# A change to a kernel

A Trainium2 kernel in raw Bass. Each change is traced through the code before it is run; then its result is given, and at the end why.

## The inputs

From the reference program:

~~~python
D_MODEL = 1024
BATCH = 1
SEQ = 1024
DEPTH = 2
DEC_BATCH = 8
DEC_SEQ = 8
PAST_LEN = 4096
PAGE_SIZE = 128
HEAD_DIM = 64
NSA_HEADS = 12
NSA_KV_HEADS = 2
NSA_GROUP = NSA_HEADS // NSA_KV_HEADS
NSA_WIDTH = NSA_HEADS * HEAD_DIM
NSA_KV_WIDTH = NSA_KV_HEADS * HEAD_DIM
CMP_BLOCK = 64
CMP_HIDDEN = 128
SLC_BLOCK = CMP_BLOCK
SLC_TOPN = 16
WINDOW = 512
Q_CHUNK = 64
FORCED_SCORE = 1e4
XATTN_HEADS = 4
XATTN_WIDTH = XATTN_HEADS * HEAD_DIM
N_MEM = 256
POOL_WINDOWS = (2, 4, 8, 16)
POOL_GROUPS = len(POOL_WINDOWS)
POOL_GROUP_DIM = 192
POOL_WIDTH = POOL_GROUPS * POOL_GROUP_DIM
POOL_STATE = max(POOL_WINDOWS) - 1
MIX_WIDTH = NSA_WIDTH + XATTN_WIDTH
NSA_IN_WIDTH = NSA_WIDTH + 6 * NSA_KV_WIDTH + 3 * NSA_HEADS + XATTN_WIDTH
POOL_IN_WIDTH = POOL_WIDTH + XATTN_WIDTH
D_FF = 2816
CONV_WIDTH = 3
REL_BUCKETS = 32
REL_MAX_DIST = 128
N_NSA_LAYERS = (DEPTH + 1) // 2
N_POOL_LAYERS = DEPTH // 2
EPS = 1e-6
NEG_INF = -1e30
kernel_name = 'nsa_pool_hybrid_decode_step'
~~~

The reference program's inputs, by name, type and shape:

~~~text
x_prompt: float32 [1, 1024, 1024]
x_sample: float32 [8, 8, 1024]
cache_nsa_kv: float32 [1, 320, 128, 4, 2, 64]
cache_nsa_win: float32 [1, 8, 512, 2, 2, 64]
cache_mem_kv: float32 [2, 8, 256, 2, 4, 64]
state_pool: float32 [1, 8, 15, 768]
state_ffn_conv: float32 [2, 8, 2, 5632]
page_table: int32 [8, 32]
mem_prompt: float32 [1, 256, 1024]
rel_bias: float32 [32, 12]
g_mix: float32 [2, 1024]
g_mem: float32 [2, 1024]
g_ffn: float32 [2, 1024]
w_in_nsa: float32 [1, 1024, 1828]
q_gain_nsa: float32 [1, 64]
k_gain_nsa: float32 [1, 64]
cmp_pos: float32 [1, 2, 64, 64]
cmp_w1: float32 [1, 2, 64, 64, 128]
cmp_b1: float32 [1, 2, 128]
cmp_w2: float32 [1, 2, 128, 64]
cmp_b2: float32 [1, 2, 64]
w_in_pool: float32 [1, 1024, 1024]
w_pool_grp: float32 [1, 4, 192, 192]
pool_scale: float32 [1, 768]
w_mem_kv: float32 [2, 1024, 512]
xq_gain: float32 [2, 64]
xk_gain: float32 [2, 64]
w_out: float32 [2, 1024, 1024]
w_up: float32 [2, 1024, 5632]
conv_w: float32 [2, 3, 5632]
conv_b: float32 [2, 5632]
w_down: float32 [2, 2816, 1024]
~~~

## The kernel

This version passes the check below. Parts that the changes do not touch are left out, as marked.

~~~python
from contextlib import ExitStack
import math
import numpy as np
import concourse.bass as bass
from concourse import mybir
F32 = mybir.dt.float32
F32R = mybir.dt.float32r
I32 = mybir.dt.int32
ALU = mybir.AluOpType
ACT = mybir.ActivationFunctionType
X = mybir.AxisListType.X
P = 128
# ... lines 13 to 17 left out
TE = SEQ + TS
T = TE + 4
# ... lines 20 to 24 left out
G, R = 2, 6
# ... lines 26 to 50 left out
NT = ((0, 512), (512, 512), (1024, T - 1024))
CUTS = 3
CUT = T // CUTS
Z_Q, Z_KS, Z_KW, Z_XQ, Z_KC, Z_VC, Z_VS, Z_VW, Z_GATE = 0, 6, 7, 8, 10, 11, 12, 13, 14
NZ = 15
NORMED = 10
WHOLE = NORMED + 2
# ... lines 58 to 81 left out
        self.nc, self.ctx, self.ins, self.outs = nc, ctx, ins, outs
        self.made, self.at = 0, {}
        self.sems_of, self.sems = None, []
        self.cleared = []
    def sb(self, ctx, name, shape, dtype=F32):
        self.made += 1
        t = ctx.enter_context(self.nc.sbuf_tensor(f"{name}_{self.made}", shape, dtype))
        self.at[t.name] = self.nc.sbuf_base - 4 * math.prod(shape[1:])
        return t
# ... lines 91 to 96 left out
    def sem(self, ctx, name):
        if self.sems_of is not ctx:
            self.sems_of, self.sems = ctx, []
            ctx.callback(self.retire, self.sems)
        self.made += 1
        self.sems.append(self.nc.alloc_semaphore(f"{name}_{self.made}"))
        return self.sems[-1]
# ... lines 104 to 120 left out
def bank_set(k, s):
    return k.ps[:, 3 * s:3 * s + 3, :].rearrange("p b n -> p (b n)")[:, 0:T]
# ... lines 123 to 159 left out
class Scaled:
    def __init__(self, k, ctx, x, out, gain, room, loaded=None):
# ... lines 162 to 172 left out
    def act(self, act, between=lambda i: None):
        for i in range(KC):
            if self.loaded and i % 2 == 0:
                act.wait_ge(self.loaded[i // 2], 16)
            act.activation(self.out[0][:, i, :], self.x[:, i, :], ACT.Copy, scale=self.gain[:, i:i + 1]).then_inc(self.rounded, 1)
# ... lines 178 to 183 left out
        for done, cols, src, after in ((self.tail_rooted, slice(SEQ, T), self.tail(), self.tail_summed),
# ... lines 185 to 188 left out
    def tail(self):
        return self.k.ps[:, 2, 0:T - SEQ]
    def body(self):
        return self.k.ps[:, 6:8, :].rearrange("p b n -> p (b n)")
    def dve(self, dve, between=lambda i: None):
        for i in range(KC):
            dve.wait_ge(self.rounded, i + 1)
            dve.scalar_tensor_tensor(out=self.out[1][:, i, :], in0=self.x[:, i, :], scalar=self.gain[:, i:i + 1],
                                     in1=self.out[0][:, i, :].bitcast(F32), op0=ALU.mult, op1=ALU.subtract).then_inc(self.split, 1)
# ... lines 198 to 210 left out
    def pe(self, pe):
        ones = self.k.cst["ones"][:, :]
        pe.wait_ge(self.added, KC)
        pe.matmul(self.tail(), ones, self.acc[:, SEQ:T], start=True, stop=True).then_inc(self.tail_summed, 1)
# ... lines 215 to 225 left out
class Split:
# ... lines 227 to 230 left out
    def act(self, act):
        for rows, i in self.chunks:
            act.activation(self.out[0][0:rows, i, :], self.src[0:rows, i, :], ACT.Copy).then_inc(self.rounded, 1)
    def dve(self, dve):
        for n, (rows, i) in enumerate(self.chunks):
            dve.wait_ge(self.rounded, n + 1)
            dve.tensor_tensor(self.out[1][0:rows, i, :], self.src[0:rows, i, :], self.out[0][0:rows, i, :].bitcast(F32),
                              ALU.subtract).then_inc(self.split, 1)
# ... lines 239 to 242 left out
class Weights:
    def __init__(self, k, ctx, name, cols, over=None):
# ... lines 245 to 263 left out
    def part(self, k, pool, t, j, s, cols):
# ... lines 265 to 269 left out
        pool.tensor_tensor(low, whole, high.bitcast(F32), ALU.subtract).then_inc(self.split, 1)
# ... lines 271 to 279 left out
        only = only or range(len(terms))
# ... lines 281 to 300 left out
def project(k, name, w, w_src, n, terms, make_tokens, read, following=(), late_load=None, next_w=None):
    cols = len(terms) * P
    with ExitStack() as ctx:
        taken = k.sem(ctx, name + "_taken")
# ... lines 305 to 340 left out
        def _(pe):
# ... lines 342 to 344 left out
            def multiply(m, j, s):
                ready = (lambda i: tokens.wait_chunk(pe, i)) if isinstance(m, int) and m == 0 else None
                pe.wait_ge(taken, m + 1)
# ... lines 348 to 353 left out
        def _(dve):
            dve.sem_inc(taken, 2)
            tokens.dve(dve)
            def take(m, j, s):
                w.wait_product(dve, m)
                read(dve, m, s).then_inc(taken, 1)
# ... lines 360 to 368 left out
def first_stage(k, ctx, w, x, x_loaded, parts, z, gain):
# ... lines 370 to 374 left out
    top = NZ * T // 8 * 8 - 2 * wide
# ... lines 376 to 419 left out
    taken = k.sem(ctx, "w_in0_taken")
# ... lines 421 to 466 left out
    def _(pool):
        w.start_pool(pool)
        for layer in range(2):
            pool.wait_ge(w_rounded, 2 * layer + 2)
            pool.tensor_tensor(w_low[layer][:, half(1), :], mem_w[:, half(1), :], w_high[layer][:, half(1), :].bitcast(F32),
                               ALU.subtract).then_inc(w_split[1], 1)
        pairs(pool, NZ, lambda m, j, s: w.part(k, pool, m, j, s, cols))
        tokens.wait_summed(pool)
        pool.memset(z[:, 0:NZ, TE:T], 0.0)
    @block.tensor
    def _(pe):
# ... lines 478 to 516 left out
        def multiply(m, j, s):
            ready = (lambda i: tokens.wait_chunk(pe, i)) if isinstance(m, int) and m == 0 else None
            pe.wait_ge(taken, m + 1)
# ... lines 520 to 523 left out
        def sums():
            pe.wait_ge(taken, 3)
# ... lines 526 to 529 left out
    def _(act):
# ... lines 531 to 534 left out
        def round_memory(layer, h):
            for i in range(h * HALF, (h + 1) * HALF):
                act.activation(mem_high[layer][:, i, :], mem[:, i, :], ACT.Copy, scale=c["g_mem"][:, layer, i:i + 1]).then_inc(mem_rounded, 1)
        def round_weights(layer, h):
            act.wait_ge(w_loaded[2 * layer + h], 16)
            act.activation(w_high[layer][:, half(h), :], mem_w[:, half(h), :], ACT.Copy).then_inc(w_rounded, 1)
# ... lines 541 to 575 left out
    def _(dve):
        def split_memory(layer, h):
            for i in range(h * HALF, (h + 1) * HALF):
                dve.wait_ge(mem_rounded, layer * KC + i + 1)
                dve.scalar_tensor_tensor(out=mem_low[layer][:, i, :], in0=mem[:, i, :], scalar=c["g_mem"][:, layer, i:i + 1],
                                         in1=mem_high[layer][:, i, :].bitcast(F32), op0=ALU.mult, op1=ALU.subtract).then_inc(mem_split, 1)
        def split_weights(layer):
            dve.wait_ge(w_rounded, 2 * layer + 1)
            dve.tensor_tensor(w_low[layer][:, half(0), :], mem_w[:, half(0), :], w_high[layer][:, half(0), :].bitcast(F32),
                              ALU.subtract).then_inc(w_split[0], 1)
# ... lines 586 to 599 left out
        dve.sem_inc(taken, 2)
# ... lines 601 to 606 left out
        dve.reciprocal(rms_token[:, :], rms_token[:, :])
        split_memory(1, 0)
        split_memory(1, 1)
        split_weights(1)
        dve.drain()
        scale(0)
        dve.wait_ge(w_split[1], 2)
        def between(i):
            if i == KC - 3:
                dve.wait_ge(row_ready, 1)
                dve.tensor_copy(row[:, :], row_bank).then_inc(row_copied, 1)
            if i == KC - 1:
                scale(1)
                finish(0)
        tokens.dve(dve, between)
        def take(m, j, s):
            w.wait_product(dve, m)
            for zm, r, banks in with_banks(k, s, z[:, m, :], tokens.rms):
                if isinstance(m, int) and m < 2:
                    last = dve.tensor_copy(zm, banks)
                else:
                    last = dve.tensor_tensor(zm, banks, r, ALU.mult)
            last.then_inc(taken, 1)
        def scale_first():
            finish(1)
            tokens.invert(dve)
            for m in range(2):
                dve.tensor_tensor(z[:, m, 0:TE], z[:, m, 0:TE], tokens.rms[:, 0:TE], ALU.mult)
        pairs(dve, NZ, take, scale_first)
    w.finish_stage(NZ, ())
def front(k, z, zs, spare, comp_k, comp_v, w1, gates):
    nc, c = k.nc, k.cst
    HN = 2 * NORMED
    OWN = NCP // 2
    QP = PAGES * 2 * G
    QO = OWN * 2 * G
    WIDE = QP + QO
    names = HEADS + COMPRESSION
    QB = 4
    units = [(m, a, cols) for m in range(NORMED) for a, cols in NT]
    SPREAD_IN = 15
    with ExitStack() as ctx:
        for name in names:
            c[name] = k.sb(ctx, name, CONSTANTS[name])
        row_len = 2 * L2 * G * 2
        rows = [spare[:, :, :].rearrange("p a n -> p (a n)")[:, 0:(PAGES + 1) * row_len].rearrange("p (a n) -> p a n", a=PAGES + 1),
# ... lines 653 to 661 stand in the diff
        sq, rms = (rows[0][:, 4 * x:4 * x + 4, :].rearrange("p a n -> p (a n)")[:, 0:B * NCS + NCP] for x in range(2))
        clamped = k.sem(ctx, "page_table_clamped")
        attention_loaded = k.sem(ctx, "attention_constants_loaded")
        gates_on = k.sem(ctx, "gates_sigmoid")
        gates_turned = k.sem(ctx, "gates_turned")
        gates_copied = k.sem(ctx, "gates_copied")
        near_loaded = k.sem(ctx, "near_bias_loaded")
        values_turned = k.sem(ctx, "values_turned")
        values_copied = k.sem(ctx, "values_copied")
        c_loaded = k.sem(ctx, "front_constants_loaded")
        heads_loaded = k.sem(ctx, "head_constants_loaded")
        tables = k.sem(ctx, "tables_ready")
        w_loaded = k.sem(ctx, "cmp_weights_loaded")
        rows_loaded = [k.sem(ctx, f"cmp_rows_loaded{s}") for s in range(2)]
        head_squared = k.sem(ctx, "head_squared")
        head_summed = k.sem(ctx, "head_summed")
        head_rooted = k.sem(ctx, "head_rooted")
        head_inverted = k.sem(ctx, "head_inverted")
# ... lines 680 to 685 stand in the diff
        hidden = k.sem(ctx, "cmp_hidden_summed")
        bias_ready = k.sem(ctx, "cmp_bias_ready")
        active = k.sem(ctx, "cmp_activated")
        mapped = k.sem(ctx, "cmp_mapped")
        finished = k.sem(ctx, "cmp_finished")
        own_moved = k.sem(ctx, "cmp_own_moved")
        own_written = k.sem(ctx, "cmp_own_written")
        squared = k.sem(ctx, "cmp_squared")
        summed = k.sem(ctx, "cmp_squares_summed")
        rooted = k.sem(ctx, "cmp_rooted")
        block = ctx.enter_context(nc.Block())
        head_sums = k.ps[0:HN, 4:4 + CUTS, 0:CUT]
        key_sums = k.ps[:, 4:6, :].rearrange("p b n -> p (b n)")[:, 0:B * NCS + NCP]
        def pages_of(b):
            return PAGES + (1 if b == 0 else OWN if b == B - 1 else 0)
        def hidden_bank(b, kv, cols):
            return k.ps[:, b % 2, kv * WIDE:kv * WIDE + cols]
        def mapped_keys(b, n):
            return k.ps[:, 2 + b % 2, 0:n]
        def mapped_values(b, n):
            return k.ps[0:n, 2 + b % 2, P:2 * P]
        def key_cols(b):
            return slice(b * NCS, b * NCS + (NCS if b < B else NCP))
        @block.sync
        def _(sp):
            for name in HEADS:
                sp.dma_start(c[name][:], k.ins[name]).then_inc(heads_loaded, 16)
            for kv in range(2):
                sp.dma_start(w1[:, kv, :, :], k.ins["cmp_w1"][:, kv, :, :]).then_inc(w_loaded, 16)
            for name in COMPRESSION:
                sp.dma_start(c[name][:], k.ins[name]).then_inc(c_loaded, 16)
            sp.wait_ge(clamped, 1)
            for b in range(B):
                if b >= 2:
                    sp.wait_ge(hidden, b - 1)
                load_some_pages(k, sp, mybir.EngineType.SP, b, 0, PAGES // 2, k.ins["cmp_pages"], rows[b % 2], rows_loaded[b % 2])
            for name in ATTENTION:
                sp.dma_start(c[name][:], k.ins[name]).then_inc(attention_loaded, 16)
            sp.wait_ge(hidden, B)
            load_near_bias(k, sp, near_loaded)
# ... lines 726 to 733 stand in the diff
            pool.wait_ge(attention_loaded, 16 * len(ATTENTION))
            pool.wait_ge(near_loaded, 16)
            pool.memset(k.block_bias, NEG)
            pool.drain()
            pool.tensor_tensor(k.edge_bias, k.near_bias[:, :, 0:1].broadcast_to([P, H, P]),
                               c["edge_mask"][:, :].rearrange("p (h n) -> p h n", h=1).broadcast_to([P, H, P]), ALU.add)
            pool.tensor_copy(k.block_bias[:, :, 14:18], k.near_bias[:, :, CB - 1:256:CB])
            pool.tensor_copy(k.block_bias[:, :, 0:14], k.near_bias[:, :, 0:1].broadcast_to([P, H, 14]))
            pool.drain().then_inc(tables, 1)
        @block.tensor
        def _(pe):
            pe.wait_ge(heads_loaded, 16 * len(HEADS))
            for m in range(NORMED):
                pe.wait_ge(head_squared, m + 1)
                for cut in range(CUTS):
                    last = pe.matmul(head_sums[:, cut, :], c["head_pick"][:, m, :], head_sq[:, m % 2, cut * CUT:(cut + 1) * CUT],
                                     start=m == 0, stop=m == NORMED - 1)
                last.then_inc(head_summed, 1)
            def spread_tile(m):
                for u in range(m * len(NT), (m + 1) * len(NT)):
                    _, a, cols = units[u]
                    if u >= 3:
                        pe.wait_ge(normed, u - 2)
                    for part in range(2):
                        last = pe.matmul(k.ps[:, 4 + u % 3, 0:cols], spread_w[:, m, :], rstd_parts[:, part, a:a + cols],
                                         start=part == 0, stop=part == 1)
                    last.then_inc(spread, 1)
            def hidden_layer(b, between=()):
                cols = pages_of(b) * 2 * G
                pe.wait_ge(rows_loaded[b % 2], (b // 2 + 1) * (16 * PAGES))
                if b >= 2:
                    pe.wait_ge(active, b - 1)
                todo = list(between)
                for kv in range(2):
                    for l2 in range(L2):
                        view = rows[b % 2][:, 0:pages_of(b), :].rearrange("p a (k l c) -> p k l a c", k=2, l=L2)[:, kv, l2, :, :]
                        last = pe.matmul(hidden_bank(b, kv, cols), w1[:, kv, l2, :], view, start=l2 == 0, stop=l2 == L2 - 1)
                        if todo and l2 % 12 == 11:
                            spread_tile(todo.pop(0))
                last.then_inc(hidden, 1)
                for m in todo:
                    spread_tile(m)
            def second(b):
                pe.wait_ge(active, min(b, B - 1) + 1)
                if b >= 2:
# ... lines 779 to 806 left out
            pe.wait_ge(w_loaded, 32)
            pe.wait_ge(pos_placed, 1)
            hidden_layer(0)
            pe.wait_ge(gates_on, 1)
            for t in range(QT):
                last = pe.transpose(k.ps[:, 2 + 5 * (t // 4), (t % 4) * P:(t % 4 + 1) * P], z[:, Z_GATE, t * P:(t + 1) * P], c["ident"][:, :])
            last.then_inc(gates_turned, 1)
            pe.wait_ge(spread_rounded, 1)
            for b in range(1, B):
                if b == 1:
                    pe.wait_ge(head_split, 1)
                if b == B - 1:
                    pe.wait_ge(own_written, 2 * G)
                hidden_layer(b, range((b - 1) * 5, b * 5) if b < 3 else ())
                if 3 <= b < 3 + 2 * G:
                    own_move(b - 3)
                if b == 1:
                    pe.wait_ge(gates_copied, 1)
                second(b - 1)
            turn_values(0)
            turn_values(1)
            second(B - 1)
            turn_values(2)
            turn_values(3)
            second(B)
            pe.wait_ge(squared, 1)
            for a, w in ((0, B * NCS), (B * NCS, NCP)):
                last = pe.matmul(key_sums[:, a:a + w], c["halves"][:, :], sq[:, a:a + w], start=True, stop=True)
            last.then_inc(summed, 1)
        @block.vector
        def _(dve):
            table = c["page_table"][:, :]
            dve.tensor_scalar(table, table, 0, k.n_pages - 1, ALU.max, ALU.min).then_inc(clamped, 1)
            dve.wait_ge(c_loaded, 16 * len(COMPRESSION))
            dve.tensor_copy(rows[0][:, PAGES, :].rearrange("p (n c) -> p n c", c=2 * G),
                            c["cmp_pos"][:, :, :].rearrange("p k (l o) -> p (k l) o", o=1).broadcast_to([P, 2 * L2, 2 * G])).then_inc(pos_placed, 1)
            dve.wait_ge(head_rooted, 1)
            dve.reciprocal(head_rstd, head_rstd).then_inc(head_inverted, 1)
            dve.wait_ge(hidden, 1)
            dve.tensor_tensor(bias[:, 0:2], k.ps[:, 0, 0:2 * WIDE].rearrange("p (k n) -> p k n", k=2)[:, :, QP],
                              c["cmp_b1"][:, :], ALU.add).then_inc(bias_ready, 1)
            dve.wait_ge(gates_turned, 1)
            for half in range(2):
                turned_gates = k.ps[:, 2 + 5 * half, :].rearrange("p (t n) -> p t n", t=QB)
                for branch, j in enumerate((1, 2, 0)):
                    last = dve.tensor_copy(gates[:, QB * half:QB * half + QB, :, :, branch].rearrange("p t r g -> p t g r"),
# ... lines 853 to 859 stand in the diff
                dve.scalar_tensor_tensor(out=z[:, m, a:a + cols], in0=z[:, m, a:a + cols], scalar=c["gains"][:, m:m + 1],
                                         in1=k.ps[:, 4 + u % 3, 0:cols], op0=ALU.mult, op1=ALU.mult).then_inc(normed, 1)
            def finish(b):
                n = NCS if b < B else NCP
                dve.wait_ge(mapped, b + 1)
                dve.tensor_scalar(kc[:, key_cols(b)], mapped_keys(b, n), c["cmp_b2k"][:, 0:1], None, ALU.add)
                dve.tensor_tensor(comp_v[0:n, b, :], mapped_values(b, n), c["cmp_b2v"][0:n, :], ALU.add).then_inc(finished, 1)
            for b in range(1, B):
                if b < 3:
                    for u in range((b - 1) * SPREAD_IN, b * SPREAD_IN):
                        scale(u)
                elif b < 3 + 2 * G:
                    kv, g = (b - 3) // G, (b - 3) % G
                    ov = rows[1][:, PAGES:PAGES + OWN, :].rearrange("p a (k l g c) -> p k g l a c", k=2, l=L2, g=G)[:, kv, g, :, :, :]
                    dve.wait_ge(own_moved, b - 2)
                    dve.tensor_copy(ov, k.ps[:, 7, :].rearrange("p (a c l) -> p l a c", l=L2, c=2)).then_inc(own_written, 1)
                finish(b - 1)
            def copy_values(i):
                dve.wait_ge(hidden, B)
                dve.wait_ge(values_turned, i + 1)
                dve.tensor_copy(k.vals[:, i // 2, 4 * (i % 2):4 * (i % 2) + 4, :],
                                k.ps[:, 6 + i % 2, :].rearrange("p (t n) -> p t n", t=4)).then_inc(values_copied, 1)
            copy_values(0)
            copy_values(1)
            finish(B - 1)
            finish(B)
            dve.drain()
            dve.tensor_tensor(sq[:, :], kc[:, :], kc[:, :], ALU.mult).then_inc(squared, 1)
            copy_values(2)
            copy_values(3)
            dve.wait_ge(rooted, 1)
            dve.reciprocal(rms[:, :], rms[:, :])
            dve.drain()
            for b in (slice(0, B), slice(B, B + 1)):
                n = NCS if b.start == 0 else NCP
                at = slice(0, B * NCS) if b.start == 0 else key_cols(B)
                dve.scalar_tensor_tensor(out=comp_k[:, b, 0:n], in0=kc[:, at].rearrange("p (b n) -> p b n", n=n), scalar=c["gains"][:, Z_KS:Z_KS + 1],
                                         in1=rms[:, at].rearrange("p (b n) -> p b n", n=n), op0=ALU.mult, op1=ALU.mult)
        @block.scalar
        def _(act):
            def load_half(b, a=PAGES // 2, e=PAGES):
                load_some_pages(k, act, mybir.EngineType.Activation, b, a, e, k.ins["cmp_pages"], rows[b % 2], rows_loaded[b % 2])
            for m in range(NORMED):
                if m >= 2:
                    act.wait_ge(head_summed, m - 1)
                act.activation(head_sq[:, m % 2, :], z[:, m, :], ACT.Square).then_inc(head_squared, 1)
                if m == 1:
                    act.wait_ge(clamped, 1)
                if 1 <= m <= 8:
                    at = PAGES // 2 + (m - 1) % 4 * 4
                    load_half((m - 1) // 4, at, at + 4)
            act.wait_ge(head_summed, NORMED)
# ... lines 912 to 918 stand in the diff
                act.wait_ge(hidden, b + 1)
                if b >= 2:
                    act.wait_ge(mapped, b - 1)
                for kv in range(2):
                    last = act.activation(hid[:, b % 2, kv, 0:cols].rearrange("p (g a c) -> p a g c", g=G, c=2),
                                          hidden_bank(b, kv, cols).rearrange("p (a g c) -> p a g c", g=G, c=2), ACT.Gelu_apprx_tanh, bias=bias[:, kv:kv + 1])
                last.then_inc(active, 1)
                if b + 2 < B:
                    load_half(b + 2)
            act.wait_ge(summed, 1)
            act.activation(rms[:, :], key_sums, ACT.Sqrt, bias=c["norm_bias"][:, Z_KS:Z_KS + 1],
                           scale=c["norm_scale"][:, Z_KS:Z_KS + 1]).then_inc(rooted, 1)
def prompt_attention(k, z, gates, area, comp_k, comp_v, mix):
    nc, c = k.nc, k.cst
    WK = WINDOW + P
    CUTW = 3 * P
    NEAR = 2 * P
    SMALL = 4 * P
    RING = 3
    PERIODS = [(i, x) for i in range(R) for x in range(QT // 2)]
# ... lines 939 to 944 stand in the diff
        sel_small = k.sb(ctx, "logits_selected_small", [P, RING, G, SMALL])
        win_small = k.sb(ctx, "logits_window_small", [P, RING, G, SMALL])
        sel_large = k.sb(ctx, "logits_selected_large", [P, RING - 1, G, SEQ])
        win_large = k.sb(ctx, "logits_window_large", [P, RING - 1, G, WK])
        lc = k.sb(ctx, "logits_blocks", [P, 2 * RING, G, NCP])
        mx = k.sb(ctx, "maxima", [P, 2 * RING, G * 3, 3])
        nmx = k.sb(ctx, "negated_maxima", [P, 2 * RING, G * 3])
        sums = k.sb(ctx, "sums", [P, 2 * RING, G * 3])
        coef = k.sb(ctx, "coefficients", [P, 2 * RING, G * 3])
        pt = k.sb(ctx, "probs_turned", [P, 4, 512])
        third = z[:, Z_KC:Z_GATE, :].rearrange("p a n -> p (a n)")
        third_sel = third[:, 0:G * SEQ].rearrange("p (g n) -> p g n", g=G)
        third_win = third[:, G * SEQ:G * (SEQ + WK)].rearrange("p (g n) -> p g n", g=G)
        rows_stored = k.sem(ctx, "rows_stored")
        stored = k.sem(ctx, "windows_stored")
        tails_loaded = k.sem(ctx, "bias_tails_loaded")
        scored = k.sem(ctx, "scored")
        taken = k.sem(ctx, "scores_taken")
        biased = k.sem(ctx, "biased")
        exped = k.sem(ctx, "exped")
        scaled = k.sem(ctx, "probs_scaled")
        turned = k.sem(ctx, "turned")
        copied = k.sem(ctx, "turned_copied")
        valued = k.sem(ctx, "valued")
        placed = k.sem(ctx, "outputs_placed")
        block = ctx.enter_context(nc.Block())
        def slot(u):
            return u // 2 % RING * 2 + u % 2
        def selected(u):
            s = u // 2 % RING
            if u % 2 == 0:
                return sel_small[:, s, :, :]
            return sel_large[:, s, :, :] if s < RING - 1 else third_sel
        def window(u):
            s = u // 2 % RING
            if u % 2 == 0:
                return win_small[:, s, :, :]
            return win_large[:, s, :, :] if s < RING - 1 else third_win
        def widths(u):
            w = (units[u][1] + 1) * P
            return w, w if u % 2 == 0 else WK
        def group_list(u):
            t = units[u][1]
            first = 0 if u % 2 == 0 else t - 4
            every = [("s", y * P, y) for y in range(t + 1)]
            every += [("w", (y - first) * P, y) for y in range(first, t + 1)]
            every += [("c", 0, 0)]
            return [(u, every[y:y + 2]) for y in range(0, len(every), 2)]
        groups, ends = [], []
        for u in range(UN):
            groups += group_list(u)
            ends.append(len(groups))
        NGR = len(groups)
        NB = -(-NGR // 2)
        places = {}
        starts = [0] + [2 * ((ends[2 * p + 1] - 1) // 2) - 1 for p in range(NP)]
        for f in range(AHEAD, PHASES):
            places.setdefault(f - AHEAD, []).append((1, f))
        starts[0] = PHASES - AHEAD
        for p in range(NP - 2):
# ... lines 1005 to 1017 stand in the diff
            for q in range(L):
                sp.dma_start(k.row_tail[q:ROWS:L, :], k.row_dram[0, :, P - 1 - q:P - 1 - q + TAIL]).then_inc(tails_loaded, 16)
                sp.dma_start(k.row_far[q:ROWS:L, :], k.row_dram[0, :, 0:2]).then_inc(tails_loaded, 16)
            for dst, src in ((k.outs["win_k"][:, :, 0:WINDOW - L], k.ins["win_k"][:, :, L:WINDOW]),
                             (k.outs["win_v"][:, 0:WINDOW - L, :], k.ins["win_v"][:, L:WINDOW, :])):
                sp.dma_start(dst, src).then_inc(stored, 16)
            sp.wait_ge(stored, 2 * 16)
        @block.gpsimd
        def _(pool):
            pool.memset(mix[:, :, TE:T], 0.0)
        @block.tensor
        def _(pe):
# ... lines 1030 to 1037 stand in the diff
                t, keys = ((large, [(Z_KW, first, first + CUTW)]), (small, [(Z_KS, 0, (small + 1) * P)]),
                           (small, [(Z_KW, 0, (small + 1) * P)]), (large, [(Z_KS, 0, wl - 512)]),
                           (large, [(Z_KS, wl - 512, wl)]), (large, [(Z_KW, first + CUTW, first + WK)]))[f]
                for tile, a, e in keys:
                    for g in range(G):
                        d = group_rows(g)
                        last = pe.matmul(bank(at, g)[:, 0:e - a], z[d, i, t * P:(t + 1) * P], z[d, tile, a:e], start=True, stop=True)
                if f in (0, 5):
                    n, t = (CUTW, small) if f == 0 else (WK - CUTW, large)
                    for g in range(G):
                        d = group_rows(g)
                        last = pe.matmul(bank(at, g)[:, n:n + NCP], z[d, i, t * P:(t + 1) * P], comp_k[d, B, 0:NCP], start=True, stop=True)
                last.then_inc(scored, 1)
            def turn(a):
                if a >= NGR:
                    return
# ... lines 1054 to 1061 stand in the diff
                        at_col = (2 * y + g) * P
                        last = pe.transpose(turned_bank(a)[0:w, at_col:at_col + P], src[:, g, col:col + w], c["ident"][:, :])
                last.then_inc(turned, 1)
            def values(a):
                if a >= NGR:
                    return
                u, group = groups[a]
                pe.wait_ge(copied, a + 1)
                first = a == 0 or groups[a - 1][0] != u
                if first and u >= 2:
                    pe.wait_ge(placed, u - 1)
                for y, (what, _, tile) in enumerate(group):
                    for g in range(G):
                        d = group_rows(g)
                        w, v = {"s": (P, k.vals[:, 0, tile, d]), "w": (P, k.vals[:, 1, tile, d]), "c": (NCP, comp_v[0:NCP, B, d])}[what]
                        last = pe.matmul(out(u)[d, :], v, pt[0:w, a % 4, (2 * y + g) * P:(2 * y + g + 1) * P],
                                         start=first and y == 0, stop=what == "c")
                if group[-1][0] == "c":
                    last.then_inc(valued, 1)
            for p, f in [(0, f) for f in range(PHASES)] + [(1, f) for f in range(AHEAD)]:
                score(p, f)
            for j in range(-1, NB):
                if j >= 0:
                    for p, f in places.get(2 * j, ()):
                        score(p, f)
                turn(2 * j + 2)
                turn(2 * j + 3)
                if j >= 0:
                    for p, f in places.get(2 * j + 1, ()):
                        score(p, f)
                    values(2 * j)
                    values(2 * j + 1)
        @block.vector
        def _(dve):
            dve.memset(mx[:], LOWEST)
            dve.drain()
            def near(h):
                return k.near_bias[:, h, :]
            def far(h, n):
                return k.near_bias[:, h, 0:1].broadcast_to([P, n])
            def take(dst, src, bias, u, which, x):
                return dve.tensor_tensor_reduce(dst, src, bias, 1.0, LOWEST, ALU.add, ALU.max, mx[:, slot(u), which, x:x + 1])
            def causal(u, at, dst, g, branch):
                w = widths(u)[0]
                n = min(w, NEAR)
                h = units[u][0] + g * R
# ... lines 1108 to 1123 left out
            def phase(p, f):
# ... lines 1125 to 1135 left out
                for g in range(G):
# ... lines 1137 to 1154 left out
                    last.then_inc(taken, 1)
# ... lines 1156 to 1205 left out
        def _(act):
# ... lines 1207 to 1225 left out
            def copy(a):
# ... lines 1227 to 1229 left out
                for rows, first, end in ((P, 0, full), (NCP, full, len(group) * 2 * P)):
                    if first < end:
                        last = act.activation(pt[0:rows, a % 4, first:end], turned_bank(a)[0:rows, first:end], ACT.Copy)
                last.then_inc(copied, 1)
            def place(u):
                i, t = units[u]
                act.wait_ge(valued, u + 1)
                act.activation(mix[:, i, t * P:(t + 1) * P], out(u), ACT.Copy).then_inc(placed, 1)
# ... lines 1238 to 1282 left out
def sample_attention(k, octx, zs, comp_k, comp_v, mix, past, spare, past_spare, first, following):
# ... lines 1284 to 1296 left out
    with ExitStack() as ctx:
# ... lines 1298 to 1351 left out
        taken = k.sem(ctx, "scores_taken")
# ... lines 1353 to 1358 left out
        copied = [k.sem(ctx, f"turned_copied{x}") for x in range(2)]
# ... lines 1360 to 1387 left out
        def _(pe):
# ... lines 1389 to 1424 left out
            def score(b, u):
                s = b % BUFFERS
                at = b * NS + u
                if at >= 3:
                    pe.wait_ge(taken, at - 2)
# ... lines 1430 to 1433 left out
            def turn(b, n):
# ... lines 1435 to 1439 left out
                pe.wait_ge(copied[at % 2], at // 2) if at >= 2 else None
# ... lines 1441 to 1444 left out
            def values(b, n):
# ... lines 1446 to 1449 left out
                pe.wait_ge(copied[at % 2], at // 2 + 1)
# ... lines 1451 to 1488 left out
        def copy(eng, b, n):
# ... lines 1490 to 1493 left out
            for rows, a, e in ((P, 0, full), (L, full, len(group))):
                if a < e:
                    dst = pt[0:rows, at % 3, a:e, :]
                    src = k.ps[0:rows, 4 + at % 2, a * ROWS:e * ROWS].rearrange("p (a n) -> p a n", a=e - a)
                    last = eng.activation(dst, src, ACT.Copy) if eng is nc.scalar else eng.tensor_copy(dst, src)
            last.then_inc(copied[at % 2], 1)
        @block.scalar
        def _(act):
# ... lines 1502 to 1504 left out
            for x in range(4):
                last = act.activation(newv[:, 2 * x:2 * x + 2, :, :], k.ps[0:L, 4 + x, :].rearrange("p (b v n) -> p b v n", b=2, v=2), ACT.Copy)
            last.then_inc(newv_copied, 1)
            act.wait_ge(blocks_turned, 1)
            for x in range(2):
                last = act.activation(lct[:, 4 * x:4 * x + 4, :], k.ps[0:NCS, 3 * x, 0:4 * ROWS].rearrange("p (b n) -> p b n", b=4), ACT.Copy)
# ... lines 1511 to 1541 left out
        def _(dve):
# ... lines 1543 to 1558 left out
            dve.tensor_tensor(lc[:, :, :], lc[:, :, :], mm[:, :].rearrange("p (b o) -> p b o", o=1).broadcast_to([ROWS, B, NCS]),
                              ALU.subtract).then_inc(blocks_lowered, 1)
# ... lines 1561 to 1600 left out
            def take(b, u):
# ... lines 1602 to 1604 left out
                if u == 0:
                    dve.tensor_tensor_reduce(lw[0:ROWS, b % 2, 0:WINDOW], bank, k.row_window[:, 0:WINDOW], 1.0, LOWEST, ALU.add, ALU.max,
                                             lw[0:ROWS, b % 2, WIN:WIN + 1]).then_inc(taken, 1)
# ... lines 1608 to 1619 left out
                last.then_inc(taken, 1)
# ... lines 1621 to 1665 left out
def memory_attention(k, layer, xq, mix_out, past=None, ahead=0, reload=None):
# ... lines 1667 to 1669 left out
    with ExitStack() as ctx:
# ... lines 1671 to 1836 left out
        def _(act):
            def place(n):
                act.wait_ge(back, n + 1)
                if n < QT:
                    last = act.activation(mix_out[:, :, n * P:(n + 1) * P], k.ps[:, BACK, 0:2 * P].rearrange("p (c n) -> p c n", c=2), ACT.Copy)
                else:
                    for h in range(XH):
# ... lines 1844 to 1846 left out
                        last = act.activation(samples(mix_out[rows, h // 2, :])[:, b0:b0 + NB4, :], src, ACT.Copy)
# ... lines 1848 to 1860 left out
            def copy_second(n):
# ... lines 1862 to 1866 left out
                act.activation(pt[:, 2 * (n % 2) + 1, :], k.ps[:, 5, :], ACT.Copy).then_inc(second_copied, 1)
# ... lines 1868 to 1876 left out
def pooled_input(k, w, w_src, x, x_saved, mix, xn, following):
# ... lines 1878 to 1884 left out
    HR = 4
    cols = KC * P
    head = (CUTS - 1) * CUT
    with ExitStack() as ctx:
# ... lines 1889 to 1891 left out
        spread_w = k.sb(ctx, "query_spread", [HR, 2, P])
        high = k.sb(ctx, "pooled_high", [P, NPC // 2, T], F32R)
        low = k.sb(ctx, "pooled_low", [P, NPC // 2, T], F32R)
# ... lines 1895 to 1897 left out
        at = [0]
# ... lines 1899 to 1903 left out
        held = [in_spare(T) for _ in range(2)]
# ... lines 1905 to 1917 left out
        taken = k.sem(ctx, "banks_taken")
# ... lines 1919 to 1943 left out
        def _(sp):
# ... lines 1945 to 1948 left out
            sp.dma_start(spread_w[:], k.ins["head_spread"][0:HR, 0:2, :]).then_inc(loaded, 16)
# ... lines 1950 to 1960 left out
        def _(pool):
            w.start_pool(pool)
            pool.memset(mix[:, 3, TE:T], 0.0)
            for t in range(w.parted, NTILES):
                w.part(k, pool, t, t // 2, t % 2, cols)
                if t == 2:
                    pool.wait_ge(x_saved, 16 * KC)
                    tokens.wait_read(pool)
                    for n in range(2):
                        pool.memset(ext[n][:, 0:PST], 0.0)
                        pool.memset(held[n][:, TE:T], 0.0)
                    pool.drain().then_inc(zeroed, 1)
                    tokens.wait_summed(pool)
                    pool.memset(mix[:, NPC:NPC + 2, TE:T], 0.0)
                if t == NTILES - 2:
# ... lines 1976 to 1978 left out
                    pool.tensor_tensor(wl[:], raw, wh[:].bitcast(F32), ALU.subtract).then_inc(weights_split, 1)
            w.part_next(k, pool, NTILES, following)
        @block.tensor
        def _(pe):
            w.start_pe(pe)
            def tile(t):
                if t >= 2:
                    pe.wait_ge(taken, t - 1)
                w.multiply(pe, t, t % 2, terms, cut_set(k, t % 2), (lambda i: tokens.wait_chunk(pe, i)) if t == 0 else None)
            def group(n):
# ... lines 1989 to 1991 left out
                if n < 2:
                    pe.wait_ge(taken, NTILES - 1 + n)
# ... lines 1994 to 2009 left out
            def head_spread(u):
# ... lines 2011 to 2014 left out
                pe.matmul(k.ps[:, 6 + (u + 1) % 2, 0:CUT], spread_w[:, m, :], rstd[:, piece(x_)], start=True, stop=True).then_inc(spread, 1)
            tile(0)
            tile(1)
            pe.wait_ge(taken, 1)
# ... lines 2019 to 2031 left out
            head_spread(0)
            head_spread(1)
            group(4)
            head_spread(2)
            head_spread(3)
            head_spread(4)
            head_spread(5)
            group(5)
        @block.vector
        def _(dve):
# ... lines 2042 to 2049 left out
            def take(n):
# ... lines 2051 to 2054 left out
                last.then_inc(taken, 1)
                dve.drain().then_inc(placed, 1)
            def lower(n):
                ph, pl = parts_of(n)
                dve.wait_ge(rounded, n + 1)
                dve.tensor_tensor(pl, pooled[n], ph.bitcast(F32), ALU.subtract).then_inc(split, 1)
            def sums(n):
# ... lines 2062 to 2079 left out
                dve.scalar_tensor_tensor(out=pooled[n][:, 0:SEQ], in0=cp[:, PST:EP], scalar=share, in1=ep[:, PST:EP],
                                         op0=ALU.mult, op1=ALU.subtract)
                dve.scalar_tensor_tensor(out=samples(pooled[n]), in0=cs[:, :, PST:ES], scalar=share, in1=es[:, :, PST:ES],
                                         op0=ALU.mult, op1=ALU.subtract)
                dve.drain().then_inc(done, 1)
            dve.wait_ge(zeroed, 1)
            for n in range(2):
# ... lines 2087 to 2089 left out
                last.then_inc(taken, 1)
# ... lines 2091 to 2096 left out
            def query(m):
# ... lines 2098 to 2100 left out
                last.then_inc(taken, 1)
# ... lines 2102 to 2115 left out
            for u in range(2 * CUTS):
# ... lines 2117 to 2119 left out
                dve.scalar_tensor_tensor(out=q, in0=q, scalar=c["gains"][:, NORMED + m:NORMED + m + 1],
                                         in1=k.ps[:, 6 + (u + 1) % 2, 0:CUT], op0=ALU.mult, op1=ALU.mult).then_inc(normed, 1)
        @block.scalar
        def _(act):
# ... lines 2124 to 2126 left out
            def round_high(n):
                act.wait_ge(done, n + 1)
                act.activation(parts_of(n)[0], pooled[n], ACT.Copy).then_inc(rounded, 1)
            def out(n):
                m = order[n]
                act.wait_ge(multiplied, n + 1)
                act.activation(in_cuts(mix[:, m, :]), cut_set(k, n % 2), ACT.Copy, scale=c["pool_scale"][:, m:m + 1]).then_inc(scaled, 1)
            def square(m, sq):
                act.wait_ge(taken, NPC + m + 1)
                act.activation(sq[:, 0:T], mix[:, NPC + m, :], ACT.Square).then_inc(squared, 1)
# ... lines 2137 to 2140 left out
            for n, ch in enumerate(order):
# ... lines 2142 to 2144 left out
                act.activation(es[:, :, 0:PST], state[:, ch, :].rearrange("p (b n) -> p b n", b=B), ACT.Copy).then_inc(state_placed, 1)
                act.wait_ge(placed, n + 1)
                act.wait_ge(state_placed, n + 1)
                act.activation(tails[:, ch, 0:PST], ep[:, SEQ:EP], ACT.Copy)
                act.activation(tails[:, ch, PST:].rearrange("p (b n) -> p b n", b=B), es[:, :, L:ES], ACT.Copy).then_inc(tailed, 1)
# ... lines 2150 to 2168 left out
def conv_ffn(k, layer, w, xn, x, following=(), result=None, saved=None):
# ... lines 2170 to 2178 left out
    with ExitStack() as ctx:
# ... lines 2180 to 2182 left out
        gh = k.sb(ctx, "gated_high", [P, most, T], F32R)
        gl = k.sb(ctx, "gated_low", [P, most, T], F32R)
        tails = k.sb(ctx, "conv_tails", [P, 2 * FC, 2 * (1 + B)])
        ext = k.sb(ctx, "conv_ext", [P, 2, W])
        y = k.sb(ctx, "conv_out", [P, 2, T])
        taken = k.sem(ctx, "banks_taken")
# ... lines 2189 to 2197 left out
        rms = k.sb(ctx, "ffn_rms", [P, T])
# ... lines 2199 to 2216 left out
        def _(sp):
# ... lines 2218 to 2231 left out
            if result is not None:
                for m in range(KC):
                    sp.wait_ge(taken, ALL - KC + m + 3)
# ... lines 2235 to 2250 left out
        def _(pe):
            w.start_pe(pe)
            def up_step(p, m, base):
                for av in range(2):
                    t = m * 2 + (base + av)
                    pe.wait_ge(taken, t + 1)
                    ready = (lambda i: norm.wait_chunk(pe, i)) if isinstance(t, int) and t == 0 else None
                    w.multiply(pe, t, av, [(P, h, l) for h, l in up], cut_set(k, av), ready)
            def down_step(p, m, n):
                pe.wait_ge(finished, starts[p] + n + 1)
                for s in range(2):
                    t = m * 2 + (down_base(p) + s)
                    pe.wait_ge(taken, t + 1)
                    w.multiply(pe, t, s, [(P, gh[:, i, :], gl[:, i, :]) for i in range(n)], cut_set(k, s))
            def sums():
                pe.wait_ge(taken, 3)
                norm.pe(pe)
            def last_down(p, n):
                for only in (range(0, n - 1), range(n - 1, n)):
                    pe.wait_ge(finished, starts[p] + only[-1] + 2)
                    for s in range(2):
                        t = down_base(p) + s
                        pe.wait_ge(taken, t + 1)
# ... lines 2274 to 2278 left out
        def _(act):
            norm.act(act)
            act.wait_ge(constants_loaded, 16 * len(CONVOLUTION))
            def up_step(p, m, base):
# ... lines 2283 to 2296 left out
                act.activation(gh[:, bass.ds(m, 1), :].rearrange("p a n -> p (a n)"), y[:, 1, :], ACT.Copy).then_inc(rounded, 1)
            stream(act, up_step, lambda p, m, n: None)
        @block.vector
        def _(dve):
            dve.sem_inc(taken, 2)
# ... lines 2302 to 2313 left out
            def first_products():
                for av in range(2):
# ... lines 2316 to 2318 left out
                    last.then_inc(taken, 1)
# ... lines 2320 to 2324 left out
            def take(t, av):
# ... lines 2326 to 2328 left out
                last.then_inc(taken, 1)
# ... lines 2330 to 2360 left out
            def finish(p, m):
# ... lines 2362 to 2364 left out
                dve.tensor_tensor(low, y[:, 1, :], high, ALU.subtract).then_inc(finished, 1)
# ... lines 2366 to 2368 left out
            for p, n in enumerate(PARTS):
# ... lines 2370 to 2374 left out
                with dve.Fori(0, KC // 2) as m:
                    for s in range(2):
# ... lines 2377 to 2379 left out
                        last.then_inc(taken, 1)
# ... lines 2381 to 2384 left out
CONSTANTS = dict(
# ... lines 2386 to 2389 left out
    head_pick=[P, NORMED, 2 * NORMED], head_spread=[2 * NORMED, NORMED, P], head_scale=[2 * NORMED, 2], head_bias=[2 * NORMED, 2],
    relx=[BUCKETS + 1, H], gains=[P, NORMED + 2], xk_gain=[P, 2], g_mix=[P, 2, KC], g_mem=[P, 2, KC],
# ... lines 2392 to 2400 left out
HEADS = ["head_pick", "head_spread", "head_scale", "head_bias"]
# ... lines 2402 to 2405 left out
def decoder(nc, ins, outs, n_pages):
    with ExitStack() as ctx:
        k = Kernel(nc, ctx, ins, outs)
        k.n_pages = n_pages
        k.ps = ctx.enter_context(nc.psum_tensor("banks", [P, 8, 512], F32))
# ... lines 2411 to 2414 left out
        k.x_dram = nc.dram_tensor("tokens_scratch", [P, KC, T], F32, kind="Internal").ap()
        k.row_dram = nc.dram_tensor("bias_row_scratch", [P, H, RW], F32, kind="Internal").ap()
        k.row_stored = ctx.enter_context(nc.semaphore("bias_row_stored"))
        x = k.sb(ctx, "x", [P, KC, T])
# ... lines 2419 to 2422 left out
        def two_parts(octx, name, n):
            return tuple(k.sb(octx, name + x, [P, n, T], F32R) for x in ("_high", "_low"))
# ... lines 2425 to 2440 left out
        with ExitStack() as l0:
# ... lines 2442 to 2452 left out
            z = k.sb(lz, "z", [P, NZ, T])
# ... lines 2454 to 2472 left out
        with ExitStack() as l1:
            mix = k.sb(l1, "mixed", [P, NPC + 2, T])
# ... lines 2475 to 2489 left out
    at = np.concatenate([g * PG + np.arange(P) for g in groups] + [g * PG + np.arange(P, PG) for g in groups])
    return at, np.array(POOLW)[at // PG]
def shape_constants():
# ... lines 2493 to 2518 left out
    pick = np.zeros((P, NORMED, 2 * NORMED), f)
    for m in range(NORMED):
# ... lines 2521 to 2523 left out
    out["head_spread"] = pick.transpose(2, 1, 0).copy()
    out["head_scale"] = np.stack([np.repeat(scale[:NORMED], 2), np.full(2 * NORMED, scale[0])], 1).astype(f)
    out["head_bias"] = np.stack([np.repeat(bias[:NORMED], 2), np.full(2 * NORMED, bias[0])], 1).astype(f)
# ... lines 2527 to 2531 left out
    widths = pool_channels()[1].reshape(NPC, P).T
# ... lines 2533 to 2536 left out
def lay_out(a):
# ... lines 2538 to 2546 left out
    d["x"] = con(np.pad(x, ((0, T - TE), (0, 0))).T.reshape(KC, P, T))
    d["mem"] = con(a["mem_prompt"][0].T.reshape(KC, P, NMEM))
# ... lines 2549 to 2572 left out
    d["xk_gain"] = con(twice(a["xk_gain"]).T)
# ... lines 2574 to 2577 left out
    d["cmp_b1"] = con(a["cmp_b1"][0].T)
# ... lines 2579 to 2581 left out
    d["pool_scale"] = a["pool_scale"][0][pch].reshape(NPC, P).T
# ... lines 2583 to 2608 left out
_OUTS = dict(y=[P, KC, T], rows=[P, Z_GATE - Z_KS, T], win_k=[B, P, WINDOW], win_v=[B, WINDOW, P],
             mem_k=[2, P, 2, NMEM], mem_v=[2, P, 2, 2 * P], pool=[P, NPC, PST * (1 + B)],
             conv=[2, P, 2 * FC, 2 * (1 + B)])
def kernel(**inputs):
# ... lines 2613 to 2622 left out
    y = o["y"].transpose(2, 1, 0).reshape(T, D_MODEL)
    y_prompt, y_sample = y[None, :SEQ], y[SEQ:TE].reshape(B, L, D_MODEL)
    at = {s: c - Z_KS for s, c in enumerate((Z_KC, Z_VC, Z_KS, Z_VS, Z_KW, Z_VW))}
    rows = np.stack([o["rows"][:, at[s], :].T.reshape(T, G, HD) for s in range(6)], 1)
# ... lines 2627 to 2640 left out
~~~

## The check

Each version is built for the chip and then run in the instruction-level simulator with its race detector on. The run must end, and the outputs must be finite and agree with the reference within bounds. A version can fail by a data race, a semaphore race, a deadlock, NaN or inf, wrong values, a read of memory that it has not written, or a refusal by the build. The simulator fills memory that was never written with NaN and refuses most reads of bytes that still belong to an earlier tile.

## Change 1, to the kernel above

~~~diff
--- before.py
+++ after.py
@@ -653,9 +653,9 @@
                 k.sb(ctx, "cmp_rows", [P, PAGES + OWN, row_len])[:, :, :]]
         with ExitStack() as until_summed:
             head_sq = k.sb(until_summed, "head_squares", [P, 2, T])
-        rstd_parts = k.sb(ctx, "rstd_parts", [HN, 2, T], F32R)
+        rstd_parts = k.sb(ctx, "rstd_parts", [P, 2, T], F32R)
         head_rstd = comp_v[:, :, :].rearrange("p b n -> p (b n)")[0:HN, 0:T]
-        spread_w = k.sb(ctx, "spread_weights", [HN, NORMED, P], F32R)
+        spread_w = k.sb(ctx, "spread_weights", [P, NORMED, P], F32R)
         bias = k.sb(ctx, "cmp_bias", [P, 2])
         hid = k.sb(ctx, "cmp_hidden", [P, 2, 2, WIDE])
         kc = k.sb(ctx, "cmp_keys", [P, B * NCS + NCP])
@@ -680,6 +680,7 @@
         head_rounded = k.sem(ctx, "head_rounded")
         head_split = k.sem(ctx, "head_split")
         spread_rounded = k.sem(ctx, "spread_rounded")
+        parts_cleared = k.sem(ctx, "rstd_parts_cleared")
         spread = k.sem(ctx, "head_spread")
         normed = k.sem(ctx, "head_normed")
         pos_placed = k.sem(ctx, "cmp_pos_placed")
@@ -726,8 +727,12 @@
             sp.wait_ge(tables, 1)
         @block.gpsimd
         def _(pool):
+            pool.memset(rstd_parts[:, :, :].bitcast(F32), 0.0)
+            pool.drain().then_inc(parts_cleared, 1)
+            pool.memset(spread_w[:, :, :].bitcast(F32), 0.0)
+            pool.drain()
             pool.wait_ge(heads_loaded, 16 * len(HEADS))
-            pool.tensor_copy(spread_w[:, :, :], c["head_spread"][:, :, :]).then_inc(spread_rounded, 1)
+            pool.tensor_copy(spread_w[0:HN, :, :], c["head_spread"][:, :, :]).then_inc(spread_rounded, 1)
             pool.wait_ge(gates_on, 1)
             pool.wait_ge(normed, NORMED * len(NT))
             pool.tensor_copy(zs[:, 0:NZ, :], z[:, :, SEQ:TE])
@@ -853,7 +858,7 @@
                                            turned_gates[:, :, 32 * j:32 * j + H].rearrange("p t (g r) -> p t g r", g=G))
             last.then_inc(gates_copied, 1)
             dve.wait_ge(head_rounded, 1)
-            dve.tensor_tensor(rstd_parts[:, 1, :], head_rstd, rstd_parts[:, 0, :].bitcast(F32), ALU.subtract).then_inc(head_split, 1)
+            dve.tensor_tensor(rstd_parts[0:HN, 1, :], head_rstd, rstd_parts[0:HN, 0, :].bitcast(F32), ALU.subtract).then_inc(head_split, 1)
             def scale(u):
                 m, a, cols = units[u]
                 dve.wait_ge(spread, u + 1)
@@ -912,7 +917,8 @@
             act.activation(in_cuts(head_rstd), head_sums, ACT.Sqrt, bias=c["head_bias"][:, 0:1], scale=c["head_scale"][:, 0:1]).then_inc(head_rooted, 1)
             act.activation(z[:, Z_GATE, :], z[:, Z_GATE, :], ACT.Sigmoid).then_inc(gates_on, 1)
             act.wait_ge(head_inverted, 1)
-            act.activation(rstd_parts[:, 0, :], head_rstd, ACT.Copy).then_inc(head_rounded, 1)
+            act.wait_ge(parts_cleared, 1)
+            act.activation(rstd_parts[0:HN, 0, :], head_rstd, ACT.Copy).then_inc(head_rounded, 1)
             act.wait_ge(bias_ready, 1)
             for b in range(B):
                 cols = QP if b < B - 1 else WIDE
@@ -939,6 +945,7 @@
     NP = len(PERIODS)
     PHASES = 6
     AHEAD = 3
+    SB, TB = 4, 2
     units = [(i, t) for i, x in PERIODS for t in (x, QT - 1 - x)]
     UN = len(units)
     with ExitStack() as ctx:
@@ -1005,13 +1012,13 @@
             for f in range(PHASES):
                 places.setdefault(starts[p] + f * (starts[p + 1] - starts[p]) // PHASES, []).append((p + 2, f))
         def bank(f, g):
-            return k.ps[:, (G * f + g) % 3, :]
+            return k.ps[:, (G * f + g) % SB, :]
         def group_rows(g):
             return slice(g * HD, (g + 1) * HD)
         def out(u):
             return k.ps[:, 6 + u % 2, 0:P]
         def turned_bank(a):
-            return k.ps[:, 3 + a % 3, :]
+            return k.ps[:, SB + a % TB, :]
         @block.sync
         def _(sp):
             sp.dma_start(k.outs["rows"], z[:, Z_KS:Z_GATE, :]).then_inc(rows_stored, 16)
@@ -1030,8 +1037,8 @@
             def score(p, f):
                 i, x = PERIODS[p]
                 at = p * PHASES + f
-                if at >= 1:
-                    pe.wait_ge(taken, G * at - 1)
+                if at >= SB // G:
+                    pe.wait_ge(taken, G * (at - SB // G + 1))
                 small, large = x, QT - 1 - x
                 wl = (large + 1) * P
                 first = (large - 4) * P
@@ -1054,8 +1061,8 @@
                 u, group = groups[a]
                 if a == 0 or groups[a - 1][0] != u:
                     pe.wait_ge(scaled, u + 1)
-                if a >= 3:
-                    pe.wait_ge(copied, a - 2)
+                if a >= TB:
+                    pe.wait_ge(copied, a - TB + 1)
                 for y, (what, col, _) in enumerate(group):
                     src, w = {"s": (selected(u), P), "w": (window(u), P), "c": (lc[:, slot(u), :, :], NCP)}[what]
                     for g in range(G):
~~~

### Trace

1. The hunks in order.
 - `rstd_parts` and `spread_w` grow from HN = 20 rows to 128; their bytes per partition stay the same.
 - New semaphore `parts_cleared`.
 - Pool: memset of all of `rstd_parts`, a drain that raises `parts_cleared`, memset of all of `spread_w`, a drain, then the copy narrowed to rows 0:HN.
 - DVE: the low part of `rstd_parts` is written on rows 0:HN.
 - ACT: a wait on `parts_cleared`, then the high part on rows 0:HN.
 - `prompt_attention`: SB, TB = 4, 2. `bank` runs over banks 0-3 and `turned_bank` over banks 4-5. The waits on `taken` and `copied` are rewritten.

2. Shapes of the new matmul. `spread_tile` issues `pe.matmul(k.ps[:, 4 + u % 3, 0:cols], spread_w[:, m, :], rstd_parts[:, part, a:a + cols]`. Both operands now have 128 rows, so the contraction covers rows 20 to 127 as well. Those rows are zero in both once the memsets are done, so they add 0 and the product keeps its meaning. Both memsets go through a F32 view of an SBUF tile, which Pool may write.

3. `spread_w`: who writes before the PE reads? Pool memsets it, drains, waits for `heads_loaded`, copies rows 0:20 and raises `spread_rounded`. The PE waits `spread_rounded` for 1 before `hidden_layer(1, ...)`, the first call with spread tiles. The Trainium skill says consecutive Pool instructions are no barrier between the Q7 cores; the drain between memset and copy covers that. This part closes.

4. `rstd_parts` after its clearing. ACT waits `parts_cleared` for 1, writes part 0 and raises `head_rounded`. DVE waits for that, writes part 1 and raises `head_split`. The PE waits `head_split` for 1 at b == 1. The clearing is therefore before both row writes and before the spread reads. The later side is ordered; the earlier side is still open.

5. Which bytes does `rstd_parts` occupy? The allocation lines are `with ExitStack() as until_summed:`, `head_sq = k.sb(until_summed, "head_squares", [P, 2, T])`, and then, outside that stack, `rstd_parts = k.sb(ctx, "rstd_parts", [P, 2, T], F32R)`. `k.sb` enters `nc.sbuf_tensor` in the stack given to it, and the tensor is released when that stack closes. It also records its address from `nc.sbuf_base`, which moves as a stack does. The `with` body holds only the `head_sq` line, so the stack closes at once and the base returns. T = 1024 + 64 + 4 = 1092, so `head_sq` takes 2 * 1092 * 4 = 8736 bytes per partition. `rstd_parts` is the next allocation and also takes 2 * 1092 * 4 = 8736 bytes. The two names cover exactly the same bytes.

6. When is `head_sq` live? ACT for m = 0 to 9 runs `act.activation(head_sq[:, m % 2, :], z[:, m, :], ACT.Square).then_inc(head_squared, 1)`. The PE waits `head_squared` for m + 1 and reads `head_sq[:, m % 2, ...]` in three cuts of 364 columns; the last one raises `head_summed`. The buffer is live from the start of the block until `head_summed` is 10, the value in `act.wait_ge(head_summed, NORMED)`. Before the change the first write under the name `rstd_parts` was ACT's copy behind that wait, which made the sharing safe.

7. Is the new memset behind any such wait? The Pool block begins with `pool.memset(rstd_parts[:, :, :].bitcast(F32), 0.0)`. Nothing stands before it: no wait on `head_summed`, `head_squared` or anything else within this block. ACT begins the same block with the square for m = 0, which has no wait either, since `if m >= 2` skips it. At m = 0 ACT writes bytes 0 to 4367 of the buffer and at m = 1 bytes 4368 to 8735. Pool writes zeros over all 8736 in the same interval.

8. Could another chain order them? `parts_cleared` is waited on by ACT only after all ten squares and after `head_inverted`, so it orders the memset before the copy to part 0, not before or after the squares. `head_squared` and `head_summed` have no Pool waiter. The PE's first wait is `heads_loaded`, and its following waits are on `head_squared`; neither involves Pool. The engines have separate instruction streams and meet only through semaphores, as the Trainium skill's overview states. So memset against square 0 is a write-write pair with no order on any schedule, and memset against the PE's read of square 0 is a write-read pair with no order. If the zeros land after a square, sums for some heads would be too small, so values could be wrong too, but the missing order comes first.

9. Do the bytes of `spread_w` have the same trouble? It is allocated after `rstd_parts`, hence beyond the 8736 bytes of `head_sq`. No name printed in this function shares it. Its memset does not touch the squares.

10. Score banks in `prompt_attention`. `bank(at, g)` is (2 * at + g) % 4: phase 0 takes banks 0, 1; phase 1 takes 2, 3; phase 2 takes 0, 1 again. `if at >= 2: pe.wait_ge(taken, 2 * (at - 1))`. At phase 2 the value is 2, at phase 3 it is 4, at phase 10 it is 18. The printed `last.then_inc(taken, 1)` stands in the loop over g, giving two per phase, so 2 * (at - 1) means phase at - 2 is fully taken. The reuse is covered.

11. Turned banks: 4 + a % 2. For a = 2 the wait is `copied` 1, for a = 3 it is 2, and for a = 10 it is 9. `copy(a)` raises `copied` once, so a - 1 means copy a - 2 is complete, the last user of that bank. Banks 0-3, 4-5 and 6-7 do not overlap.

12. Could the tighter `copied` wait lock up? `turn(2j + 2)` needs copy 2j, and `turn(2j + 3)` needs copy 2j + 1; both were turned in the pass before. Their `pt` slots were last used by groups 2j - 4 and 2j - 3, whose values were issued two passes before. ACT's exact interleaving is in left-out lines; the printed ones show no cycle.

13. Weighing. The bank changes hold in the printed lines. The clearing of `rstd_parts` strikes the live bytes of `head_sq` at the start of the block, unordered with both ACT's writes and the PE's reads, on every schedule. The race detector is expected to report that before any comparison of values.

Verdict before the run: it fails with a data race (chance of passing: 3 in 100).

### Result

The version failed with a data race.

~~~text
RaceCondition: Single-core race (core 0)
WRITE(rstd_parts_90) without proper synchronization with prior op WRITE(head_squares_89) which is Activation instruction #48, but this WRITE is only synchronized with Activation instructions through #47.
Prior Instruction I-2952 : ACT Activation out=[dt.float32@head_squares_89_set:[[2184, 128], [1, 1092]]] in=[dt.float32@z_28_set:[[16380, 128], [1, 1092]], 0, 1, 0] func=ActivationFunctionType.Square  update:S[head_squared_109]++1
Current Instruction I-2046 :  PL Memset out=[dt.float32@rstd_parts_90_set:[[2184, 128], [1, 2184]]] mode=Const constant=0 
~~~

## Trying a fix

Step 7 found it. The current write is Pool's memset of `rstd_parts_90`, with no wait in front; the prior is ACT's square into `head_squares_89`, instruction #48, where Pool is synchronized only through #47. The clearing must follow `head_summed` 10, after the `spread_w` work, which needs no such wait.

~~~diff
--- before.py
+++ after.py
@@ -728,10 +728,11 @@
         @block.gpsimd
         def _(pool):
-            pool.memset(rstd_parts[:, :, :].bitcast(F32), 0.0)
-            pool.drain().then_inc(parts_cleared, 1)
             pool.memset(spread_w[:, :, :].bitcast(F32), 0.0)
             pool.drain()
             pool.wait_ge(heads_loaded, 16 * len(HEADS))
             pool.tensor_copy(spread_w[0:HN, :, :], c["head_spread"][:, :, :]).then_inc(spread_rounded, 1)
+            pool.wait_ge(head_summed, NORMED)
+            pool.memset(rstd_parts[:, :, :].bitcast(F32), 0.0)
+            pool.drain().then_inc(parts_cleared, 1)
             pool.wait_ge(gates_on, 1)
             pool.wait_ge(normed, NORMED * len(NT))
~~~

`head_summed` 10 follows the PE's last read of the squares, and the PE has by then waited for all ten `head_squared` increments, so both the writes and the reads precede the clearing. No cycle arises: those sums need neither Pool nor `parts_cleared`. ACT still waits before its copy. The remaining risk is `prompt_attention`, which the run had not judged: two turned banks with ACT's order of `copy` and `place` partly left out could hide a deadlock. Passing is likely. Chance of passing: 85 in 100.

The patched version passed the check.

The patched version passed in the simulator and was not run on a chip. The patch cures the fault: `pool.wait_ge(head_summed, NORMED)` puts the clearing behind the last use of the squares, and the zero rows stay. It gives up clearing `rstd_parts` while the squares are still being summed. The bank hunks passed only together with the rest, so no run tested them alone.

## Why change 1 failed

The rule comes from the code: bytes that a closed stack released are reused by the next allocation, so its first write must be ordered after the old users, here by their last signal. Before the change that write was ACT's copy, behind `act.wait_ge(head_summed, NORMED)` and `head_inverted`. A chip is exposed too: by the Trainium skill's architecture overview, engines run in parallel and meet through semaphores. Zeros over an unread square would spoil the head norms.

The trace in hindsight. The trace's forecast was right: steps 5 to 8 decided the case and hold. The result bears out T = 1092, which step 5 derived from partly left-out lines. Step 8's write-read pair with the PE was not the reported one, but the added wait orders it as well.

Steps 10 to 12 leaned on left-out DVE and ACT lines. The patched version keeps the four score banks, the two turned banks and both rewritten waits, so those close for the simulator; nothing is settled there for a chip. No second fault showed.

To carry over. When a change adds or moves earlier a write of a tile that lies on bytes which a scoped tile released, list the last users of the released bytes and check that the write is ordered after them. A semaphore raised after the clear protects only later users.
